# A change to a kernel

A Trainium2 kernel in raw Bass for eight cores. Each change is traced through the code before it is run; then its result is given, and at the end why.

## The inputs

From the reference program:

~~~python
D_MODEL = 1024
BATCH = 4
SEQ = 4096
DEPTH = 4
CHUNK = 64
N_A_LAYERS = DEPTH // 2
N_B_LAYERS = DEPTH - N_A_LAYERS
GMLP_BLOCK = 128
GMLP_WIDTH = D_MODEL
GMLP_GROUPS = 8
GMLP_GROUP_DIM = GMLP_WIDTH // GMLP_GROUPS
ATTN_HEADS = 16
HEAD_DIM = D_MODEL // ATTN_HEADS
LEFT_CHUNKS = 8
BAND_CHUNKS = LEFT_CHUNKS + 1
BAND = BAND_CHUNKS * CHUNK
REL_CLIP = 256
FFN_HIDDEN = 4 * D_MODEL
RMS_EPS = 1e-6
LN_EPS = 1e-5
NEG_INF = -1e30
def setup_inputs(seed: int = 0) -> dict:
    key = jax.random.key(seed)
    ks = jax.random.split(key, 16)
    nrm = jax.random.normal
    D, W, G, H = D_MODEL, GMLP_WIDTH, GMLP_GROUPS, ATTN_HEADS
    return {
        "x": nrm(ks[0], (BATCH, SEQ, D), jnp.float32),
        "norm_g": 1.0 + 0.1 * nrm(ks[1], (DEPTH, 4, D), jnp.float32),
        "a_w_in": nrm(ks[2], (N_A_LAYERS, D, 2 * W), jnp.float32) * D ** -0.5,
        "a_ln_g": 1.0 + 0.1 * nrm(ks[3], (N_A_LAYERS, W), jnp.float32),
        "a_ln_b": 0.02 * nrm(ks[4], (N_A_LAYERS, W), jnp.float32),
        "a_w_s": nrm(ks[5], (N_A_LAYERS, G, GMLP_BLOCK, GMLP_BLOCK), jnp.float32) * GMLP_BLOCK ** -0.5,
        "a_b_s": 1.0 + 0.1 * nrm(ks[6], (N_A_LAYERS, G, GMLP_BLOCK), jnp.float32),
        "a_w_out": nrm(ks[7], (N_A_LAYERS, W, D), jnp.float32) * W ** -0.5,
        "kv_norm_g": 1.0 + 0.1 * nrm(ks[8], (D,), jnp.float32),
        "w_k": nrm(ks[9], (D, D), jnp.float32) * D ** -0.5,
        "w_v": nrm(ks[10], (D, D), jnp.float32) * D ** -0.5,
        "b_w_q": nrm(ks[11], (N_B_LAYERS, D, D), jnp.float32) * D ** -0.5,
        "b_rel_bias": 0.5 * nrm(ks[12], (N_B_LAYERS, H, 2 * REL_CLIP + 1), jnp.float32),
        "b_w_o": nrm(ks[13], (N_B_LAYERS, D, D), jnp.float32) * D ** -0.5,
        "w_up": nrm(ks[14], (DEPTH, D, FFN_HIDDEN), jnp.float32) * D ** -0.5,
        "w_down": nrm(ks[15], (DEPTH, FFN_HIDDEN, D), jnp.float32) * FFN_HIDDEN ** -0.5,
    }
~~~

## The kernel

This version passes the check below. Parts that the changes do not touch are left out, as marked.

~~~python
from contextlib import ExitStack
import numpy as np
import concourse.bass as bass
import concourse.mybir as mybir
from concourse.bass_utils import run_bass_kernel_spmd
F32 = mybir.dt.float32
BF16 = mybir.dt.bfloat16
I32 = mybir.dt.int32
AF = mybir.ActivationFunctionType
ALU = mybir.AluOpType
FSLOTS = 3
MSLOTS = 2
RMS_EPS = 1e-6
LN_EPS = 1e-5
MASK = -1e30
HIGH = 3.0e38
TAIL = 2
SLOTS = [
    (None, [("load", 0), ("A", 0, 0)]),
    ((0, 0, 0), [("load", 1), ("A", 1, 0)]),
    ((1, 0, 0), [("A", 0, 1)]),
    ((0, 1, 0), [("A", 1, 1)]),
# ... lines 23 to 41 left out
TILES = [(0, 1, 2, 3), (0, 1), (2, 3)]
# ... lines 43 to 52 left out
    for half in range(2):
# ... lines 54 to 59 left out
def prenorm_steps(norm):
    tiles = TILES[norm[3]]
    for t in tiles:
        yield 0.7, ("psq", norm, t)
    yield 0.5, ("pchain", norm, tiles[0], len(tiles))
    yield 0.9, ("phs", norm, tiles[0])
    for i, t in enumerate(tiles[1:]):
        yield (0.1 if i else 0.7), ("phs", norm, t)
        yield 0.6, ("ptr", norm, tiles[i])
    yield 0.7, ("ptr", norm, tiles[-1])
def postmlp_steps(g, l, p):
    yield 1.0, ("fchain", g, l, p)
    for t in TILES[p]:
        yield 0.7, ("fadd", g, l, p, t)
def join_steps(g, l, p, alone=False):
    norm = ("m", g, l, p)
    tiles = TILES[p]
    if alone:
        yield 0.0, ("gate", g, l, p, 0)
    for t in tiles:
        if alone:
            if t < 3:
                yield 0.0, ("gate", g, l, p, t + 1)
            yield 0.0, ("out", g, l, p, t)
        elif l < 2:
            yield (1.0 if t else 2.0), ("gate", g, l, p, t)
            yield 1.6, ("out", g, l, p, t)
        else:
            yield 1.0, ("out", g, l, p, t)
        yield 0.0, ("msq", g, l, p, t)
        yield 0.5, ("mmul", g, l, p, t)
        yield 0.0, ("mchain", g, l, p, t)
        yield 0.0, ("madd", g, l, p, t)
        if t > tiles[0]:
            yield 0.3, ("psq", norm, t - 1)
        if t == tiles[0] + 2:
            yield 0.3, ("pchain", norm, tiles[0], 2)
    if len(tiles) == 4:
        yield 0.3, ("phs", norm, 0)
        yield 0.3, ("phs", norm, 1)
    yield 0.7, ("psq", norm, tiles[-1])
    yield 0.7, ("pchain", norm, tiles[-2], 2)
    if len(tiles) == 4:
        yield 0.3, ("ptr", norm, 0)
    yield 0.3, ("phs", norm, tiles[-2])
    if len(tiles) == 4:
        yield 0.3, ("ptr", norm, 1)
    yield 0.3, ("phs", norm, tiles[-1])
    yield 0.5, ("ptr", norm, tiles[-2])
    yield 0.7, ("ptr", norm, tiles[-1])
def mixer_steps(parts, alone):
    for part in parts:
        kind, g = part[0], part[1]
        if kind == "store":
            yield from postmlp_steps(g, 3, part[2])
            for t in TILES[part[2]]:
                yield 0.0, ("store", g, part[2], t)
        if kind == "load":
            if g != 2:
                for t in range(4):
                    yield 0.0, ("x", g, t)
            if g > 2:
                yield 4.5, ("landing", g)
            yield from prenorm_steps(("x", g, 0, 0))
        if kind == "A":
            l = part[2]
            yield 0.0, ("mgain", g, l, 0)
            yield 0.0, ("lngain", g, l)
            if l == 1:
                yield from postmlp_steps(g, 0, 0)
                yield from prenorm_steps(("f", g, 0, 0))
            for half in range(2):
                for t in range(4):
                    yield 0.8, ("v", g, l, half, t)
                    if half == 1:
                        yield 0.0, ("bn", g, l, t)
            yield 0.0, ("lnchain", g, l)
            for c in range(8):
                yield 1.0, ("u", g, l, c)
                if c % 2:
                    yield 0.0, ("lnid", g, l, c // 2)
            yield 0.0, ("bsrow", g, l)
            for t in range(4):
                yield 0.5, ("lnadd", g, l, t)
            yield from join_steps(g, l, 0, alone)
        if kind == "KV":
            yield from postmlp_steps(g, 1, 0)
            yield from prenorm_steps(("f", g, 1, 0))
            if g == 0:
                for t in range(4):
                    yield 0.0, ("x", 2, t)
            for c in range(8):
                yield 0.35, ("k", g, c)
            for half in range(2):
                for t in range(4):
                    yield 0.35, ("vv", g, half, t)
        if kind == "B":
            l, p = part[2:]
            tiles = TILES[p]
            nt = len(tiles)
            items = 16 * nt
            yield 0.0, ("mgain", g, l, p)
            for h in range(2):
                yield 0.0, ("bias", g, l, p, h)
            if l == 3:
                yield from postmlp_steps(g, 2, p)
                yield from prenorm_steps(("f", g, 2, p))
            for c in range(8):
                yield 0.35, ("q", g, l, p, c)
            for n in range(items + 3):
                if n < items:
# ... lines 171 to 185 left out
def steps():
    for mlp, parts in SLOTS:
# ... lines 188 to 194 left out
        at, done = 0.0, 0
# ... lines 196 to 201 left out
        for piece in left[done:]:
            yield from piece
def tcol(t):
    return slice(t * 128, (t + 1) * 128)
def columns(p):
    return slice(TILES[p][0] * 128, TILES[p][-1] * 128 + 128)
def item(p, n):
    return n // len(TILES[p]), TILES[p][n % len(TILES[p])]
def gains_of(norm):
    kind, g, l, p = norm
    if kind == "x":
        return 0, None
    if kind == "m":
        return (l * 4 + 2) * 8, None
    if l == 1:
        return 128, (64 if g >= 1 else None)
    return (l + 1) * 32, None
class Mark:
    def __init__(self, sem, table):
        self.sem, self.table, self.n = sem, table, 0
    def tick(self, *event):
        self.n += 1
        self.table[event] = self.n
        return self.sem, 1
    def at(self, *event):
        return self.sem, self.table.get(event, 1)
def build_program():
    tables = {}
    emit(bass.Bass("TRN2", target_bir_lowering=False, dynamic_dma_scratch_size=4096), tables)
    nc = bass.Bass("TRN2", target_bir_lowering=False, dynamic_dma_scratch_size=4096)
    emit(nc, tables)
    mybir.codegen_inst_isa_subclasses(nc)
    return nc
def emit(nc, tables):
    def dram(name, shape, kind="ExternalInput", dt=F32):
        return nc.dram_tensor(name, list(shape), dt, kind=kind).ap()
# ... lines 238 to 244 left out
    lnb_d = dram("a_ln_b", [2, 1024])
    wsT_d = dram("wsT", [2, 128, 1024])
    bs_d = dram("bs", [2, 1024])
    wout_d = dram("a_w_out", [2, 2, 128, 4096])
# ... lines 249 to 256 left out
    def sb(name, shape, dt):
        return nc.alloc_sbuf_tensor(name, list(shape), dt)
    hcur = [sb(f"hcur{i}", [128, 4, 1024], F32) for i in range(2)]
    KT = [sb(f"KT{i}", [128, 8, 512], BF16) for i in range(2)]
    VA = [sb(f"VA{i}", [128, 4, 1024], BF16) for i in range(2)]
    hidT = sb("hidT", [128, 32, 512], BF16)
    hnT = [sb(f"hnT{i}", [128, 8, 512], BF16) for i in range(2)]
    vF = sb("vF", [128, 4, 1024], F32)
    uT = sb("uT", [128, 8, 512], BF16)
    rtmp = [sb(f"rtmp{i}", [128, 512], BF16) for i in range(2)]
    hs = [sb(f"hs{i}", [128, 1024], BF16) for i in range(4)]
    gb = [sb(f"gb{i}", [128, 1024], F32) for i in range(2)]
    wsT = sb("wsTs", [128, 2, 8, 128], BF16)
    L = sb("L", [128, 4160], F32)
    gT = sb("gTs", [128, 136], F32)
    stat = sb("stat", [128, 224], F32)
    lnstat = [sb(f"lnstat{i}", [128, 12], F32) for i in range(4)]
    ident = sb("identb", [128, 128], BF16)
    ones_row = sb("ones_row", [128, 128], BF16)
    hmrow = sb("hmrow", [128, 512], BF16)
    fslots = [sb(f"fslot{i}", [128, 8, 512], BF16) for i in range(FSLOTS)]
    mslots = [sb(f"mslot{i}", [128, 8, 512], BF16) for i in range(MSLOTS)]
    stage = hidT[:, 0:16, :].rearrange("p j t -> p (j t)").bitcast(F32)
    vflat = vF[:, :, :].rearrange("p t d -> p (t d)")
    qT = vflat[:, 0:2048].bitcast(BF16).rearrange("p (c t) -> p c t", c=8)
    ob = vflat[:, 2048:4096].bitcast(BF16).rearrange("p (t d) -> p t d", t=4)
    raw1 = vflat[:, 0:2048].rearrange("p (t d) -> p t d", t=4)
    otmp = vflat[:, 2048:4096].rearrange("p (i d) -> p i d", i=2)
    lnt = [L[:, 0:1024], L[:, 1024:2048]]
    bstage = L[:, 2048:3072]
    bsrow = L[:, 3072:3584].bitcast(BF16)
    sbias = [L[:, i * 640:(i + 1) * 640] for i in range(2)]
    bias = [L[:, 1280 + i * 640:1280 + (i + 1) * 640] for i in range(2)]
    P = [L[:, 2560 + i * 320:2560 + (i + 1) * 320].bitcast(BF16) for i in range(3)]
    PT = [L[:, 3520 + i * 320:3520 + (i + 1) * 320].bitcast(BF16) for i in range(2)]
    def raw0(lane, t):
        return hnT[lane][:, :, tcol(t)].bitcast(F32)
    def q_odd(g, l):
        return hnT[g % 2] if l == 2 else uT
    def vn(lane, t):
        return hnT[lane][:, 2 * t:2 * t + 2, :].rearrange("p c t -> p (c t)")
    PS = nc.alloc_psum_tensor("PS", [128, 4096], F32)
    def bank(b):
        return PS[:, b * 512:(b + 1) * 512]
    def bankT(b):
        return bank(b).bitcast(BF16).rearrange("p (c t) -> p c t", c=8)
    pair45, pair67 = PS[:, 2048:3072], PS[:, 3072:4096]
    scores = PS[:, 2048:2688]
    c_mlp, c_pre, c_ln = stat[:, 0:32], stat[:, 32:64], stat[:, 128:160]
    c_join = [stat[:, 64 + 8 * t:72 + 8 * t] for t in range(4)]
    c_mid = [stat[:, 96 + 16 * i:112 + 16 * i] for i in range(2)]
    c_max, c_sum, c_rec = stat[:, 160:164], stat[:, 168:184], stat[:, 184:200]
    c_q = [stat[:, 200:201], stat[:, 201:202]]
    def pre_cols(norm, t):
        if norm[0] == "m":
            return c_mid[t // 2], t % 2, 2, t // 2 * 2
        return c_pre, t, 4, TILES[norm[3]][0]
    fplan, mplan = [], []
    mlps, mixers, norms = [], [], []
    for step in steps():
# ... lines 317 to 333 left out
    def weights(kind, l, *s):
        if kind == "down":
            return wdn_d[l, 4 * s[0] + s[1]]
        w = {"up": wup_d, "in": win_d, "out": wout_d}[kind][l] if kind in ("up", "in", "out") else \
            {"q": wq_d, "o": wo_d}[kind][l - 2] if kind in ("q", "o") else {"k": wk_d, "v": wv_d}[kind]
        return w[s[0]]
# ... lines 340 to 342 left out
    f_keep = nc.dram_tensor("f_keep", [len(f_kept), 128, 4096], BF16, kind="Internal").ap()
    m_keep = nc.dram_tensor("m_keep", [len(m_kept), 128, 4096], BF16, kind="Internal").ap()
# ... lines 345 to 356 left out
    after = {s: t for mine in turns for s, t in zip(mine, mine[1:])}
    def weights_of(s):
        return weights(*(fplan if s[0] == "f" else mplan)[s[1]])
    def kept(s):
        return f_keep[f_kept.index(fplan[s[1]])] if s[0] == "f" else m_keep[m_kept.index(mplan[s[1]])]
    def place(s):
        return places[place_of[s]]
    def flat(s):
        return place(s).rearrange("p a b -> p (a b)")
    def released(step):
        name, at = step[0], step[1:]
        return (name == "up" and at[3] % 4 == 3 and at[4] == 1) or (name == "down" and at[5:] == (TILES[at[2]][-1], 1)) or \
            (name in ("v", "vv") and at[-1] == 3) or (name in ("u", "k", "q") and at[-1] % 4 == 3) or \
            (name == "out" and at[3] == TILES[at[2]][-1])
# ... lines 371 to 373 left out
        mine = [norm for norm in norms if t in TILES[norm[3]]]
        hs_before.update({(norm, t): last for norm, last in zip(mine[1:], mine)})
    mlp_before = dict(zip(mlps[1:], mlps))
    mixer_before = dict(zip(mixers[1:], mixers))
    gmlps = [m[:2] for m in mixers if m[1] < 2]
    gmlp_before = dict(zip(gmlps[1:], gmlps))
    with ExitStack() as es:
        def sem(name):
            return es.enter_context(nc.semaphore(name))
        def mark(name):
            return Mark(sem(name), tables.setdefault(name, {}))
        m_cast = [sem(f"cast_in{i}") for i in range(len(places))]
        m_back = [sem(f"copy_in{i}") for i in range(len(places))]
        m_stored = [sem(f"kept{i}") for i in range(len(places))]
        m_x = [[sem(f"x_in{i}{t}") for t in range(4)] for i in range(2)]
        m_out = [[sem(f"out{i}{t}") for t in range(4)] for i in range(2)]
        m_gb = [sem("gb0_in"), sem("gb1_in")]
        m_ln = [sem("lng_in"), sem("lnb_in")]
        m_bs = sem("bs_in")
        m_bias = [sem("bias0_in"), sem("bias1_in")]
        m_gT, m_id, m_hm = sem("gT_in"), sem("id_in"), sem("hm_in")
        m_ws = [sem("ws0_in"), sem("ws1_in")]
        p_up, p_down, p_tr = mark("pe_up"), mark("pe_down"), mark("pe_tr")
        p_v, p_u, p_gate, p_out = mark("pe_v"), mark("pe_u"), mark("pe_gate"), mark("pe_out")
        p_k, p_vv, p_q = mark("pe_k"), mark("pe_vv"), mark("pe_q")
        p_S, p_T, p_PV, p_oT = mark("pe_S"), mark("pe_T"), mark("pe_PV"), mark("pe_oT")
        a_set = mark("act_set")
        a_relu, a_fsq = mark("act_relu"), mark("act_fsq")
        a_psq, a_hs, a_msq = mark("act_psq"), mark("act_hs"), mark("act_msq")
        a_v, a_u, a_ln, a_bs = mark("act_v"), mark("act_u"), mark("act_ln"), mark("act_bs")
        a_k, a_vv, a_q = mark("act_k"), mark("act_vv"), mark("act_q")
        a_exp, a_oT = mark("act_exp"), mark("act_oT")
        d_set, d_self = mark("dve_set"), mark("dve_self")
        d_sqr, d_raw, d_rs, d_fadd, d_hn = mark("dve_sqr"), mark("dve_raw"), mark("dve_rs"), mark("dve_fadd"), mark("dve_hn")
        d_hq = mark("dve_hq")
        d_vn, d_gate, d_mul, d_madd = mark("dve_vn"), mark("dve_gate"), mark("dve_mul"), mark("dve_madd")
        d_sb, d_PT, d_on = mark("dve_sb"), mark("dve_PT"), mark("dve_on")
        block = es.enter_context(nc.Block())
        def arrived(s):
            i = place_of[s]
            mine = turns[i][:turns[i].index(s) + 1]
            casts = sum(first[t] for t in mine)
            return (m_cast[i], 16 * casts) if first[s] else (m_back[i], 16 * (len(mine) - casts))
        def stored(s):
            i = place_of[s]
            return m_stored[i], 16 * sum(first[t] for t in turns[i][:turns[i].index(s) + 1])
        def last_product(step):
            name, at = step[0], step[1:]
            mark = {"up": p_up, "down": p_down, "v": p_v, "vv": p_vv, "u": p_u, "k": p_k, "q": p_q, "out": p_out}[name]
            return mark.at(*(at[:4] if name == "up" else at[:6] if name == "down" else at))
        @block.sync
        def _(sp):
            used = {"f": 0, "m": 0}
            done = {"f": 0, "m": 0}
            def keep(kind):
                s = kind, used[kind]
                used[kind] += 1
                if first[s]:
                    sp.wait_ge(*arrived(s))
                    sp.dma_start(out=kept(s), in_=flat(s)).then_inc(m_stored[place_of[s]], 16)
            def load(kind, step):
                s = kind, done[kind]
                done[kind] += 1
                if s in after and not first[after[s]]:
                    sp.wait_ge(*last_product(step))
                    if first[s]:
                        sp.wait_ge(*stored(s))
                    sp.dma_start(out=flat(after[s]), in_=kept(after[s])).then_inc(m_back[place_of[s]], 16)
            out_done = {}
            for step in steps():
# ... lines 444 to 491 left out
                if name == "lngain":
# ... lines 493 to 496 left out
                    sp.dma_start(out=lnt[1], in_=lnb_d[l:l + 1, :].partition_broadcast(128)).then_inc(m_ln[1], 16)
                    sp.dma_start(out=bstage, in_=bs_d[l:l + 1, :].partition_broadcast(128)).then_inc(m_bs, 16)
                if name == "bias":
                    g, l, p, h = step[1:]
# ... lines 501 to 513 left out
            def cast(s):
                pool.dma_start(out=flat(s), in_=weights_of(s)).then_inc(m_cast[place_of[s]], 16)
            def load(kind, step):
                s = kind, done[kind]
                done[kind] += 1
                if s in after and first[after[s]]:
                    pool.wait_ge(*last_product(step))
                    if first[s]:
                        pool.wait_ge(*stored(s))
                    cast(after[s])
# ... lines 524 to 538 left out
        def _(pe):
            f = m = 0
            held = {}
            def take_f():
                nonlocal f
                pe.wait_ge(*arrived(("f", f)))
                f += 1
                return place(("f", f - 1))
            def take_m():
                nonlocal m
                pe.wait_ge(*arrived(("m", m)))
                m += 1
                return place(("m", m - 1))
            def mm8(out, lhs, rhs):
                for kc in range(8):
                    i = pe.matmul(out, lhsT=lhs(kc), rhs=rhs(kc), start=(kc == 0), stop=(kc == 7))
                return i
            pe.wait_ge(*a_set.at("ident"))
            pe.wait_ge(*d_set.at("start"))
            for step in steps():
                name, at = step[0], step[1:]
                if name == "up":
# ... lines 561 to 572 left out
                    for kc in range(4 * part, 4 * part + 4):
                        i = pe.matmul(bank(j % 4)[:, cols], lhsT=wf[:, kc, tcol(j % 4)], rhs=hnT[g % 2][:, kc, cols], start=(kc == 0), stop=(kc == 7))
                    if part:
                        i.then_inc(*p_up.tick(g, l, p, j))
                if name == "down":
# ... lines 578 to 587 left out
                    for kk in range(4 * part, 4 * part + 4):
                        i = pe.matmul(bank(t), lhsT=hidT[:, 8 * s + kk, tcol(t)], rhs=wf[:, kk, :],
                                      start=(s == 0 and kk == 0), stop=(s == 3 and kk == 7))
                    if part:
                        i.then_inc(*p_down.tick(g, l, p, half, s, t))
                if name == "ptr":
# ... lines 594 to 601 left out
                            pe.wait_ge(*d_hn.at(norm_before[norm], TILES[norm_before[norm][3]][-1]))
                        else:
                            pe.wait_ge(*a_vv.at(0, 1, t))
                    for c in range(8):
                        i = pe.transpose(out=bankT(b)[:, c, :], in_=hs[t][:, tcol(c)], identity=ident[:, :])
                    i.then_inc(*p_tr.tick(*at))
                if name == "v":
                    g, l, half, t = at
                    if t == 0:
                        w = take_m()
                    if half == 0:
                        pe.wait_ge(*d_hn.at(("f", g, 0, 0) if l else ("x", g, 0, 0), t))
                    else:
                        pe.wait_ge(*a_v.at(g, l, 0, t))
                    mm8(bank(4 + t), lambda kc: hnT[g % 2][:, kc, tcol(t)], lambda kc: w[:, kc, :]).then_inc(*p_v.tick(*at))
                if name == "u":
                    g, l, c = at
                    if c % 4 == 0:
                        w = take_m()
                    if c < 4:
                        pe.wait_ge(*a_v.at(g, l, 1, c))
                    else:
                        pe.wait_ge(*a_u.at(g, l, c - 4))
                    mm8(bank(4 + c % 4), lambda kc: w[:, kc, tcol(c % 4)], lambda kc: hnT[g % 2][:, kc, :]).then_inc(*p_u.tick(*at))
                if name == "gate":
                    g, l, p, t = at
                    if t == 0:
                        pe.wait_ge(*a_u.at(g, l, 7))
                        pe.wait_ge(*a_set.at("ws", l))
                        pe.wait_ge(*a_bs.at(g, l))
                    else:
                        pe.wait_ge(*d_gate.at(g, l, t - 1))
                    pe.wait_ge(*d_vn.at(g, l, t))
                    for half in range(2):
                        pe.matmul(bank(4 + half), lhsT=ones_row[:, :], rhs=bsrow[:, half * 512:(half + 1) * 512], start=True, stop=False)
                        for g4 in range(4):
                            gi = 4 * half + g4
                            i = pe.matmul(bank(4 + half)[:, tcol(g4)], lhsT=vn(g % 2, t)[:, tcol(gi)], rhs=wsT[:, l, gi, :], start=False, stop=(g4 == 3))
                    i.then_inc(*p_gate.tick(*at))
                if name == "out":
                    g, l, p, t = at
                    if t == TILES[p][0]:
                        wA, wB = take_m(), take_m()
                        if l >= 2:
                            pe.wait_ge(*d_on.at(g, l, p, 2 * len(TILES[p]) - 1))
                    else:
                        pe.wait_ge(*d_mul.at(g, l, p, t - 1))
                    if l < 2:
                        pe.wait_ge(*d_gate.at(g, l, t))
                    else:
                        pe.wait_ge(*a_oT.at(g, l, p, t))
                    mm8(bank(6), lambda kc: uT[:, kc, tcol(t)], lambda kc: wA[:, kc, :])
                    mm8(bank(7), lambda kc: uT[:, kc, tcol(t)], lambda kc: wB[:, kc, :]).then_inc(*p_out.tick(*at))
                if name == "k":
                    g, c = at
                    if c % 4 == 0:
                        w = take_m()
                    if c == 0:
                        pe.wait_ge(*d_hn.at(("f", g, 1, 0), 3))
                    if c > 3:
                        pe.wait_ge(*a_k.at(g, c - 4))
                    elif g > 0:
                        pe.wait_ge(*d_hq.at(g, c))
                    mm8(bank(4 + c % 4), lambda kc: w[:, kc, tcol(c % 4)], lambda kc: hnT[g % 2][:, kc, :]).then_inc(*p_k.tick(*at))
                if name == "vv":
                    g, half, t = at
                    if t == 0:
# ... lines 669 to 671 left out
                    else:
                        pe.wait_ge(*a_vv.at(g, 0, t))
                    mm8(bank(4 + t), lambda kc: hnT[g % 2][:, kc, tcol(t)], lambda kc: w[:, kc, :]).then_inc(*p_vv.tick(*at))
                if name == "q":
                    g, l, p, c = at
                    src = uT if l == 2 else hnT[g % 2]
                    if c % 4 == 0:
                        w = take_m()
# ... lines 680 to 686 left out
                    else:
                        pe.wait_ge(*d_hn.at(("f", g, 2, p), TILES[p][-1]))
                    mm8(bank(4 + c % 4)[:, columns(p)], lambda kc: w[:, kc, tcol(c % 4)], lambda kc: src[:, kc, columns(p)]).then_inc(*p_q.tick(*at))
                if name == "S":
                    g, l, p, n = at
                    h, ti = item(p, n)
                    q = (q_odd(g, l) if h % 2 else qT)[:, h // 2, tcol(ti)]
                    before, here = KT[(g - 1) % 2][:, h // 2, :], KT[g % 2][:, h // 2, :]
                    old = (4 - ti) * 128
# ... lines 696 to 700 left out
                    if g == 1:
                        pe.matmul(scores[:, 0:old], lhsT=ones_row[:, :], rhs=hmrow[:, 0:old], start=True, stop=False)
                    pe.matmul(scores[:, 0:old], lhsT=q, rhs=before[:, ti * 128:512], start=(g > 1), stop=True)
                    if ti:
                        pe.matmul(scores[:, old:512], lhsT=q, rhs=here[:, 0:ti * 128], start=True, stop=True)
                    pe.matmul(scores[:, 512:640], lhsT=q, rhs=here[:, tcol(ti)], start=True, stop=True).then_inc(*p_S.tick(*at))
                if name == "T":
                    g, l, p, n = at
# ... lines 709 to 711 left out
                    for kb in range(5):
                        i = pe.transpose(out=bankT(6)[:, kb, :], in_=P[n % 3][:, tcol(kb)], identity=ident[:, :])
                    i.then_inc(*p_T.tick(*at))
                if name == "PV":
# ... lines 716 to 720 left out
                    for kb in range(5):
                        w = ti + kb
                        i = pe.matmul(bank(7)[:, n % 8 * 64:n % 8 * 64 + 64], lhsT=PT[n % 2][:, tcol(kb)],
                                      rhs=VA[(g - 1 if w < 4 else g) % 2][:, w % 4, h * 64:h * 64 + 64], start=(kb == 0), stop=(kb == 4))
                    i.then_inc(*p_PV.tick(*at))
                if name == "oT":
# ... lines 727 to 731 left out
                    for c in range(8):
                        i = pe.transpose(out=bankT(4 + t % 2)[:, c, :], in_=ob[:, t, tcol(c)], identity=ident[:, :])
                    i.then_inc(*p_oT.tick(*at))
        @block.scalar
        def _(act):
            act.wait_ge(m_id, 16)
            act.activation(out=ident[:, :], in_=stage[:, 2048:2176], func=AF.Copy).then_inc(*a_set.tick("ident"))
            loaded = [0, 0]
            for step in steps():
                name, at = step[0], step[1:]
                if name == "upread":
# ... lines 743 to 746 left out
                    elif (g, l, p) in mlp_before:
                        before = mlp_before[g, l, p]
                        act.wait_ge(*a_fsq.at(*before, 1, TILES[before[2]][-2 + j]))
                    act.activation(out=rtmp[j % 2][:, columns(p)], in_=bank(j % 4)[:, columns(p)], func=AF.Relu).then_inc(*a_relu.tick(*at))
                if name == "downread":
                    g, l, p, half, t = at
                    act.wait_ge(*p_down.at(g, l, p, half, 3, t))
                    if t - 2 in TILES[p]:
                        act.wait_ge(*a_fsq.at(g, l, p, half, t - 2))
                    elif half == 0:
                        act.wait_ge(*d_sqr.at(g, l, p, 30 + t % 2))
                    else:
                        act.wait_ge(*a_fsq.at(g, l, p, 0, TILES[p][-2 + t % 2]))
                    act.activation(out=rtmp[t % 2][:, :], in_=bank(t), func=AF.Square,
                                   accum_out=c_mlp[:, 4 * half + t:4 * half + t + 1]).then_inc(*a_fsq.tick(*at))
                if name == "psq":
                    norm, t = at
                    kind, g, l, p = norm
                    c, i, n, _ = pre_cols(norm, t)
                    if kind == "x":
                        loaded[g % 2] += t == 0
                        act.wait_ge(m_x[g % 2][t], 16 * loaded[g % 2])
                    elif kind == "f":
                        act.wait_ge(*d_fadd.at(g, l, p, t))
                    else:
                        act.wait_ge(*d_madd.at(g, l, p, t))
                    if (norm, t) in hs_before:
                        act.wait_ge(*p_tr.at(hs_before[norm, t], t))
                    act.activation(out=hs[t][:, :], in_=hcur[g % 2][:, t, :], func=AF.Square, accum_out=c[:, i:i + 1]).then_inc(*a_psq.tick(*at))
                if name == "phs":
                    norm, t = at
                    c, i, n, first = pre_cols(norm, t)
                    act.wait_ge(*d_rs.at(norm, first))
                    act.activation(out=hs[t][:, :], in_=hcur[norm[1] % 2][:, t, :], func=AF.Copy, scale=c[:, n + i:n + i + 1]).then_inc(*a_hs.tick(*at))
                if name == "bsrow":
                    g, l = at
                    if (g, l) == gmlps[0]:
                        for i in range(2):
                            act.wait_ge(*d_set.at("mask", i))
                            act.activation(out=wsT[:, i, :, :], in_=stage[:, i * 1024:(i + 1) * 1024].rearrange("p (g i) -> p g i", g=8),
                                           func=AF.Copy).then_inc(*a_set.tick("ws", i))
                        act.wait_ge(m_hm, 16)
                        act.activation(out=hmrow[0:1, :], in_=stage[0:1, 2176:2688], func=AF.Copy).then_inc(*a_set.tick("hm"))
                    act.wait_ge(m_bs, 16 * (gmlps.index((g, l)) + 1))
                    act.activation(out=bsrow, in_=bstage, func=AF.Copy).then_inc(*a_bs.tick(*at))
                if name == "v":
                    g, l, half, t = at
                    act.wait_ge(*p_v.at(*at))
                    act.activation(out=vF[:, t, half * 512:(half + 1) * 512], in_=bank(4 + t), func=AF.Gelu_apprx_tanh).then_inc(*a_v.tick(*at))
                if name == "u":
                    g, l, c = at
                    act.wait_ge(*p_u.at(*at))
                    act.activation(out=uT[:, c, :], in_=bank(4 + c % 4), func=AF.Gelu_apprx_tanh).then_inc(*a_u.tick(*at))
                if name == "lnid":
                    g, l, t = at
                    act.wait_ge(*d_rs.at("ln", g, l))
                    act.activation(out=vF[:, t, :], in_=vF[:, t, :], func=AF.Identity, scale=c_ln[:, 8 + t:9 + t],
                                   bias=c_ln[:, 12 + t:13 + t]).then_inc(*a_ln.tick(*at))
                if name == "msq":
                    g, l, p, t = at
                    act.wait_ge(*p_out.at(*at))
                    act.activation(out=hs[t][:, :], in_=pair67, func=AF.Square, accum_out=c_join[t][:, 0:1]).then_inc(*a_msq.tick(*at))
                if name == "k":
                    g, c = at
                    act.wait_ge(*p_k.at(*at))
                    if c == 0 and g < 2:
                        act.wait_ge(*stored(turns[FSLOTS + MSLOTS + 2 * g][-1]))
                    act.activation(out=KT[g % 2][:, c, :], in_=bank(4 + c % 4), func=AF.Copy).then_inc(*a_k.tick(*at))
                if name == "vv":
                    g, half, t = at
                    act.wait_ge(*p_vv.at(*at))
                    if (half, t) == (0, 0) and g < 2:
                        act.wait_ge(*stored(turns[FSLOTS + MSLOTS + 2 * g + 1][-1]))
                    act.activation(out=VA[g % 2][:, t, half * 512:(half + 1) * 512], in_=bank(4 + t), func=AF.Copy).then_inc(*a_vv.tick(*at))
                if name == "q":
                    g, l, p, c = at
                    act.wait_ge(*p_q.at(*at))
                    act.activation(out=qT[:, c, columns(p)], in_=bank(4 + c % 4)[:, columns(p)], func=AF.Copy, scale=c_q[0])
                    act.activation(out=q_odd(g, l)[:, c, columns(p)], in_=bank(4 + c % 4)[:, columns(p)], func=AF.Copy, scale=c_q[1]).then_inc(*a_q.tick(*at))
                if name == "exp":
                    g, l, p, n = at
                    act.wait_ge(*d_sb.at(*at))
                    if n > 2:
                        act.wait_ge(*p_T.at(g, l, p, n - 3))
                    act.activation(out=P[n % 3], in_=sbias[n % 2], func=AF.Exp, scale=-1.0, bias=c_max[:, n % 4:n % 4 + 1],
                                   accum_out=c_sum[:, n % 16:n % 16 + 1]).then_inc(*a_exp.tick(*at))
                if name == "oT":
                    g, l, p, t = at
                    act.wait_ge(*p_oT.at(*at))
                    act.activation(out=uT[:, :, tcol(t)], in_=bankT(4 + t % 2), func=AF.Copy).then_inc(*a_oT.tick(*at))
        @block.vector
        def _(dve):
            def step_of(instr):
                instr.then_inc(*d_self.tick(d_self.n))
                dve.wait_ge(d_self.sem, d_self.n)
            def rsqrt(x, scale, eps, out, c, *event):
                n = out.shape[-1]
                a, y, p, q = [c[:, i * n:(i + 1) * n] for i in range(4)]
                step_of(dve.tensor_scalar(out=a, in0=x, scalar1=scale, scalar2=eps, op0=ALU.mult, op1=ALU.add))
                step_of(dve.tensor_scalar(out=y.bitcast(I32), in0=a.bitcast(I32), scalar1=-0.5, scalar2=1597463007.0,
                                          op0=ALU.mult, op1=ALU.add))
                step_of(dve.tensor_tensor(out=p, in0=y, in1=y, op=ALU.mult))
                step_of(dve.scalar_tensor_tensor(out=q, in0=p, scalar=-0.5, in1=a, op0=ALU.mult, op1=ALU.mult))
                step_of(dve.scalar_tensor_tensor(out=y, in0=q, scalar=1.5, in1=y, op0=ALU.add, op1=ALU.mult))
                step_of(dve.tensor_tensor(out=p, in0=y, in1=y, op=ALU.mult))
                step_of(dve.scalar_tensor_tensor(out=q, in0=p, scalar=-0.5, in1=a, op0=ALU.mult, op1=ALU.mult))
                dve.scalar_tensor_tensor(out=out, in0=q, scalar=1.5, in1=y, op0=ALU.add, op1=ALU.mult).then_inc(*d_rs.tick(*event))
                dve.wait_ge(*d_rs.at(*event))
            dve.memset(hmrow[:, :], 0.0)
            step_of(dve.memset(ones_row[:, :], 0.0))
            dve.memset(ones_row[0:1, :], 1.0)
            step_of(dve.memset(stat[:, 200:202], 0.0))
            dve.memset(stat[0:64, 200:201], 0.125)
# ... lines 860 to 862 left out
            for step in steps():
# ... lines 864 to 868 left out
                if name == "downread":
                    g, l, p, half, t = at
                    if t == TILES[p][0] and half == 0:
                        dve.wait_ge(m_gb[1], 16 * (mlps.index((g, l, p)) + 1))
                    dve.wait_ge(*a_fsq.at(*at))
                    if half == 0:
                        dve.tensor_tensor(out=raw0(g % 2, t), in0=bank(t).rearrange("p (c x) -> p c x", c=8),
                                          in1=gb[1][:, 0:512].rearrange("p (c x) -> p c x", c=8), op=ALU.mult).then_inc(*d_raw.tick(*at))
                    else:
                        dve.tensor_tensor(out=raw1[:, t, :], in0=bank(t), in1=gb[1][:, 512:1024], op=ALU.mult).then_inc(*d_raw.tick(*at))
                if name == "fchain":
                    g, l, p = at
                    a, b = TILES[p][0], TILES[p][-1] + 1
                    dve.wait_ge(*a_fsq.at(g, l, p, 1, b - 1))
                    step_of(dve.tensor_tensor(out=c_mlp[:, 8 + a:8 + b], in0=c_mlp[:, a:b], in1=c_mlp[:, 4 + a:4 + b], op=ALU.add))
                    rsqrt(c_mlp[:, 8 + a:8 + b], 1.0 / 1024, RMS_EPS, c_mlp[:, 12 + a:12 + b], c_mlp[:, 16:32], "mlp", *at)
                if name == "fadd":
                    g, l, p, t = at
                    h, r = hcur[g % 2][:, t, :], c_mlp[:, 12 + t:13 + t]
                    dve.scalar_tensor_tensor(out=h[:, 0:512].rearrange("p (c x) -> p c x", c=8), in0=raw0(g % 2, t), scalar=r,
                                             in1=h[:, 0:512].rearrange("p (c x) -> p c x", c=8), op0=ALU.mult, op1=ALU.add)
                    dve.scalar_tensor_tensor(out=h[:, 512:1024], in0=raw1[:, t, :], scalar=r, in1=h[:, 512:1024],
                                             op0=ALU.mult, op1=ALU.add).then_inc(*d_fadd.tick(*at))
                if name == "pchain":
                    norm, t, n = at
# ... lines 894 to 896 left out
                if name == "ptr":
# ... lines 898 to 900 left out
                    dve.wait_ge(*p_tr.at(*at))
                    i = dve.tensor_tensor(out=hnT[norm[1] % 2][:, :, tcol(t)], in0=bankT(b),
                                          in1=gT[:, gain:gain + 8].unsqueeze(2).to_broadcast([128, 8, 128]), op=ALU.mult)
                    i.then_inc(*d_hn.tick(*at))
                if name == "k" and at[1] == 0 and gains_of(("f", at[0], 1, 0))[1] is not None:
                    extra = gains_of(("f", at[0], 1, 0))[1]
                    for t in range(4):
                        dve.tensor_tensor(out=uT[:, :, tcol(t)], in0=bankT(4 + t),
                                          in1=gT[:, extra:extra + 8].unsqueeze(2).to_broadcast([128, 8, 128]), op=ALU.mult).then_inc(*d_hq.tick(at[0], t))
                if name == "bn":
                    g, l, t = at
                    dve.wait_ge(*a_v.at(g, l, 1, t))
                    dve.bn_stats(out=lnstat[t][:, 0:6], in_=vF[:, t, 0:512])
                    step_of(dve.bn_stats(out=lnstat[t][:, 6:12], in_=vF[:, t, 512:1024]))
                    step_of(dve.bn_aggr(out=c_ln[:, 2 * t:2 * t + 2], in_=lnstat[t][:, 0:12]))
                if name == "lnchain":
                    if at == gmlps[0]:
                        for i in range(2):
                            dve.wait_ge(m_ws[i], 16)
                            dve.memset(stage[:, i * 1024:(i + 1) * 1024].rearrange("p (g i) -> p g i", g=8)[64:128, :, 0:64],
                                       0.0).then_inc(*d_set.tick("mask", i))
                    mv = c_ln[:, 0:8].rearrange("p (t two) -> p t two", two=2)
                    rsqrt(mv[:, :, 1], 1.0, LN_EPS, c_ln[:, 8:12], c_ln[:, 16:32], "ln var", *at)
                    dve.scalar_tensor_tensor(out=c_ln[:, 12:16], in0=mv[:, :, 0], scalar=-1.0, in1=c_ln[:, 8:12],
                                             op0=ALU.mult, op1=ALU.mult).then_inc(*d_rs.tick("ln", *at))
                if name == "lnid":
                    g, l, t = at
                    if t == 0:
                        dve.wait_ge(m_ln[0], 16 * (gmlps.index((g, l)) + 1))
                    dve.wait_ge(*a_ln.at(*at))
                    step_of(dve.tensor_tensor(out=vF[:, t, :], in0=vF[:, t, :], in1=lnt[0], op=ALU.mult))
                if name == "lnadd":
                    g, l, t = at
                    if t == 0:
                        dve.wait_ge(m_ln[1], 16 * (gmlps.index((g, l)) + 1))
                        dve.wait_ge(*p_u.at(g, l, 7))
                    dve.tensor_tensor(out=vn(g % 2, t), in0=vF[:, t, :], in1=lnt[1], op=ALU.add).then_inc(*d_vn.tick(*at))
                if name == "gate":
                    g, l, p, t = at
                    dve.wait_ge(*p_gate.at(*at))
                    if t == 0:
                        dve.wait_ge(*a_u.at(g, l, 7))
                    dve.tensor_tensor(out=uT[:, :, tcol(t)], in0=pair45.rearrange("p (g i) -> p g i", g=8),
                                      in1=uT[:, :, tcol(t)], op=ALU.mult).then_inc(*d_gate.tick(g, l, t))
                if name == "mmul":
                    g, l, p, t = at
                    if t == TILES[p][0]:
                        dve.wait_ge(m_gb[0], 16 * (mixers.index((g, l, p)) + 1))
                    if t - 2 in TILES[p]:
                        dve.wait_ge(*d_madd.at(g, l, p, t - 2))
                    dve.wait_ge(*a_msq.at(*at))
                    dve.tensor_tensor(out=otmp[:, t % 2, :], in0=pair67, in1=gb[0][:, :], op=ALU.mult).then_inc(*d_mul.tick(*at))
                if name == "mchain":
                    g, l, p, t = at
                    rsqrt(c_join[t][:, 0:1], 1.0 / 1024, RMS_EPS, c_join[t][:, 1:2], c_join[t][:, 4:8], "join", *at)
                if name == "madd":
                    g, l, p, t = at
                    h = hcur[g % 2][:, t, :]
                    dve.scalar_tensor_tensor(out=h, in0=otmp[:, t % 2, :], scalar=c_join[t][:, 1:2], in1=h,
                                             op0=ALU.mult, op1=ALU.add).then_inc(*d_madd.tick(*at))
                if name == "sb":
                    g, l, p, n = at
                    h, ti = item(p, n)
                    if ti == TILES[p][0]:
                        biases += 1
                        dve.wait_ge(m_bias[(biases - 1) % 2], 16 * ((biases - 1) // 2 + 1))
                    dve.wait_ge(*p_S.at(*at))
                    if n > 1:
                        dve.wait_ge(*a_exp.at(g, l, p, n - 2))
                    dve.tensor_tensor_reduce(out=sbias[n % 2], in0=scores, in1=bias[h % 2], scale=-1.0, scalar=HIGH,
                                             op0=ALU.add, op1=ALU.min, accum_out=c_max[:, n % 4:n % 4 + 1]).then_inc(*d_sb.tick(*at))
                if name == "T":
                    g, l, p, n = at
                    dve.wait_ge(*p_T.at(*at))
                    if n > 1:
                        dve.wait_ge(*p_PV.at(g, l, p, n - 2))
                    dve.tensor_copy(out=PT[n % 2], in_=bank(6).bitcast(BF16)[:, 0:640]).then_inc(*d_PT.tick(*at))
                if name == "on":
                    g, l, p, b = at
# ... lines 980 to 984 left out
                    dve.tensor_tensor(out=ob[:, t0:t0 + nt, b * nh * 64:(b + 1) * nh * 64].rearrange("p t (h d) -> p h t d", h=nh),
                                      in0=bank(7).rearrange("p (h t d) -> p h t d", h=nh, t=nt), in1=r, op=ALU.mult).then_inc(*d_on.tick(*at))
def prep_inputs(x, norm_g, a_w_in, a_ln_g, a_ln_b, a_w_s, a_b_s, a_w_out, kv_norm_g, w_k, w_v,
                b_w_q, b_rel_bias, b_w_o, w_up, w_down):
# ... lines 989 to 993 left out
    gT[:, 128:136] = f(kv_norm_g).reshape(8, 128).T
    wsT = f(np.asarray(a_w_s).transpose(0, 3, 1, 2).reshape(2, 128, 1024))
    bs = f(np.asarray(a_b_s).reshape(2, 1024))
    def panels(w):
        w = f(w)
        n, k, c = w.shape
        return f(w.reshape(n, k // 128, 128, c // 512, 512).transpose(0, 3, 2, 1, 4).reshape(n, c // 512, 128, k * 4))
# ... lines 1001 to 1008 left out
    shared = {
        "gT": gT, "norm_g": norm_g.reshape(16, 1024), "a_w_in": panels(a_w_in), "a_ln_g": f(a_ln_g),
        "a_ln_b": f(a_ln_b), "wsT": wsT, "bs": bs, "a_w_out": panels(a_w_out),
        "w_k": panels(w_k[None])[0], "w_v": panels(w_v[None])[0],
        "b_w_q": panels(b_w_q), "b_w_o": panels(b_w_o), "rb": rb, "w_up": panels(w_up), "w_down": f(down),
# ... lines 1014 to 1017 left out
        b, half = c // 2, c % 2
# ... lines 1019 to 1028 left out
_PROGRAM = []
def run(inputs, trace=False):
    if not _PROGRAM:
        _PROGRAM.append(build_program())
    in_maps = prep_inputs(**inputs)
    res = run_bass_kernel_spmd(_PROGRAM[0], in_maps, core_ids=list(range(8)), trace=trace)
    out = np.empty((4, 4096, 1024), np.float32)
    for c in range(8):
        b, half = c // 2, c % 2
        out[b, half * 2048:(half + 1) * 2048] = res.results[c]["out"]
    return out, res
def kernel(**inputs):
    out, _ = run(inputs)
    return out
~~~

## The check

Each version is built for the chip and then run in the instruction-level simulator with its race detector on. The run must end, and the outputs must be finite and agree with the reference within bounds. A version can fail by a data race, a semaphore race, a deadlock, NaN or inf, wrong values, a read of memory that it has not written, or a refusal by the build. The simulator fills memory that was never written with NaN and refuses most reads of bytes that still belong to an earlier tile. The race detector takes semaphore waits and drains, with what follows from them, as order. Queue order serves between TensorE's matmuls and transposes, except in the row-tile case below; on another engine it does not order a compute instruction's write after an earlier compute instruction's read, whatever the distance. It also counts as data races, when nothing orders them, two engines on one PSUM bank and 32-partition quadrant, reads included; two matmuls from different row tiles of one tiling mode into one bank and quadrant; and two Pool instructions in which different Q7 cores both read or both write the same 16 partitions, the cores being counted from each operand's start partition. A wait on an engine's compute instruction covers its earlier compute instructions. Most reads of SBUF or PSUM bytes last written under another tensor's name are refused, padding included.

## Change 1, to the kernel above

~~~diff
--- before.py
+++ after.py
@@ -138,7 +138,7 @@
                 yield 1.0, ("u", g, l, c)
                 if c % 2:
                     yield 0.0, ("lnid", g, l, c // 2)
-            yield 0.0, ("bsrow", g, l)
+            yield 0.0, ("wsconv", g, l)
             for t in range(4):
                 yield 0.5, ("lnadd", g, l, t)
             yield from join_steps(g, l, 0, alone)
@@ -284,7 +284,6 @@
     otmp = vflat[:, 2048:4096].rearrange("p (i d) -> p i d", i=2)
     lnt = [L[:, 0:1024], L[:, 1024:2048]]
     bstage = L[:, 2048:3072]
-    bsrow = L[:, 3072:3584].bitcast(BF16)
     sbias = [L[:, i * 640:(i + 1) * 640] for i in range(2)]
     bias = [L[:, 1280 + i * 640:1280 + (i + 1) * 640] for i in range(2)]
     P = [L[:, 2560 + i * 320:2560 + (i + 1) * 320].bitcast(BF16) for i in range(3)]
@@ -400,12 +399,12 @@
         a_set = mark("act_set")
         a_relu, a_fsq = mark("act_relu"), mark("act_fsq")
         a_psq, a_hs, a_msq = mark("act_psq"), mark("act_hs"), mark("act_msq")
-        a_v, a_u, a_ln, a_bs = mark("act_v"), mark("act_u"), mark("act_ln"), mark("act_bs")
+        a_v, a_u, a_ln = mark("act_v"), mark("act_u"), mark("act_ln")
         a_k, a_vv, a_q = mark("act_k"), mark("act_vv"), mark("act_q")
         a_exp, a_oT = mark("act_exp"), mark("act_oT")
         d_set, d_self = mark("dve_set"), mark("dve_self")
         d_sqr, d_raw, d_rs, d_fadd, d_hn = mark("dve_sqr"), mark("dve_raw"), mark("dve_rs"), mark("dve_fadd"), mark("dve_hn")
-        d_hq = mark("dve_hq")
+        d_hq, d_biased = mark("dve_hq"), mark("dve_biased")
         d_vn, d_gate, d_mul, d_madd = mark("dve_vn"), mark("dve_gate"), mark("dve_mul"), mark("dve_madd")
         d_sb, d_PT, d_on = mark("dve_sb"), mark("dve_PT"), mark("dve_on")
         block = es.enter_context(nc.Block())
@@ -628,15 +627,11 @@
                     if t == 0:
                         pe.wait_ge(*a_u.at(g, l, 7))
                         pe.wait_ge(*a_set.at("ws", l))
-                        pe.wait_ge(*a_bs.at(g, l))
-                    else:
-                        pe.wait_ge(*d_gate.at(g, l, t - 1))
+                    else:
+                        pe.wait_ge(*d_biased.at(g, l, t - 1))
                     pe.wait_ge(*d_vn.at(g, l, t))
-                    for half in range(2):
-                        pe.matmul(bank(4 + half), lhsT=ones_row[:, :], rhs=bsrow[:, half * 512:(half + 1) * 512], start=True, stop=False)
-                        for g4 in range(4):
-                            gi = 4 * half + g4
-                            i = pe.matmul(bank(4 + half)[:, tcol(g4)], lhsT=vn(g % 2, t)[:, tcol(gi)], rhs=wsT[:, l, gi, :], start=False, stop=(g4 == 3))
+                    for gi in range(8):
+                        i = pe.matmul(pair45[:, tcol(gi)], lhsT=vn(g % 2, t)[:, tcol(gi)], rhs=wsT[:, l, gi, :], start=True, stop=True)
                     i.then_inc(*p_gate.tick(*at))
                 if name == "out":
                     g, l, p, t = at
@@ -778,7 +773,7 @@
                     c, i, n, first = pre_cols(norm, t)
                     act.wait_ge(*d_rs.at(norm, first))
                     act.activation(out=hs[t][:, :], in_=hcur[norm[1] % 2][:, t, :], func=AF.Copy, scale=c[:, n + i:n + i + 1]).then_inc(*a_hs.tick(*at))
-                if name == "bsrow":
+                if name == "wsconv":
                     g, l = at
                     if (g, l) == gmlps[0]:
                         for i in range(2):
@@ -787,8 +782,6 @@
                                            func=AF.Copy).then_inc(*a_set.tick("ws", i))
                         act.wait_ge(m_hm, 16)
                         act.activation(out=hmrow[0:1, :], in_=stage[0:1, 2176:2688], func=AF.Copy).then_inc(*a_set.tick("hm"))
-                    act.wait_ge(m_bs, 16 * (gmlps.index((g, l)) + 1))
-                    act.activation(out=bsrow, in_=bstage, func=AF.Copy).then_inc(*a_bs.tick(*at))
                 if name == "v":
                     g, l, half, t = at
                     act.wait_ge(*p_v.at(*at))
@@ -940,7 +933,13 @@
                     dve.wait_ge(*p_gate.at(*at))
                     if t == 0:
                         dve.wait_ge(*a_u.at(g, l, 7))
-                    dve.tensor_tensor(out=uT[:, :, tcol(t)], in0=pair45.rearrange("p (g i) -> p g i", g=8),
+                    if t == 0:
+                        dve.wait_ge(m_bs, 16 * (gmlps.index((g, l)) + 1))
+                    if t - 2 in TILES[p]:
+                        dve.wait_ge(*d_madd.at(g, l, p, t - 2))
+                    dve.tensor_tensor(out=vF[:, t, :], in0=pair45, in1=bstage, op=ALU.add).then_inc(*d_biased.tick(g, l, t))
+                    dve.wait_ge(*d_biased.at(g, l, t))
+                    dve.tensor_tensor(out=uT[:, :, tcol(t)], in0=vF[:, t, :].rearrange("p (g i) -> p g i", g=8),
                                       in1=uT[:, :, tcol(t)], op=ALU.mult).then_inc(*d_gate.tick(g, l, t))
                 if name == "mmul":
                     g, l, p, t = at
~~~

### Trace

1. The hunks in order:
   - `mixer_steps`: step `bsrow` is renamed `wsconv`, same place.
   - Views: `bsrow` (L 3072:3584) goes; `bstage` (L 2048:3072) stays.
   - Marks: `a_bs` removed, `d_biased` added.
   - PE `gate`: the `a_bs` wait goes; the `d_gate(t-1)` wait becomes `d_biased(t-1)`; the ones-row matmul goes; eight matmuls into `pair45` (banks 4, 5), each `start=True, stop=True`.
   - ACT: the step keeps the `wsT` and `hmrow` conversions and loses the `m_bs` wait and bf16 copy.
   - DVE `gate`: waits on `m_bs` and `d_madd(t-2)`, an add into `vF[:, t, :]`, a wait, then the multiply into `uT`.

2. Rename. The ACT branch tests `name == "wsconv"`, and the generator yields `("wsconv", g, l)`. PE still waits for `a_set.at("ws", l)`, ticked in that branch for the first entry of `gmlps`. No printed line still uses `a_bs` or `bsrow`. Lines 317-333 and 493-496 are left out, so a use there cannot be excluded by reading.

3. Does dropping `a_bs` lose something besides the row? It also implied that earlier ACT work was finished. `a_u(g, l, 7)` still covers the last reads of banks 4 to 7 by the `u` activations, and `d_vn(g, l, t)` covers the stationary operand. `wsT` has its own wait. The `hmrow` conversion precedes all attention activations on ACT; the S waits at 696-700 are unseen.

4. Matmuls. For gi=0..3 the columns are 0:512 of `pair45`, bank 4; for gi=4..7 bank 5; none straddles. Might the second `start=True` ruin the first result? The Trainium skill's PSUM page says that `first_mm` clears the written-bits of the whole bank and not the data. Each column block is complete after one matmul and nothing accumulates later, so all eight results stand.

5. Bias layout. Formerly row 0 of `ones_row` is one and the rest zero, so every partition received `bs[gi*128 + i]` in column gi*128+i. Now `bs_d[l:l + 1, :].partition_broadcast(128)` puts the same 1024 values on every partition of `bstage`, and the add is columnwise. The values agree, now in fp32.

6. Operands. The add takes one PSUM input of [128,1024] and one SBUF input, output SBUF fp32; `mmul` has the same two-bank form. The multiply has `vF` viewed as [128,8,128] fp32 and `uT` [128,8,128] bf16, both starting at partition 0: one start quadrant, so the hang condition for two SBUF inputs does not arise. The read after write on `vF` is held by `dve.wait_ge(*d_biased.at(g, l, t))`.

7. Bank reuse. At t=0 PE waits for `a_u(7)`. At t=1 it waits for `d_biased(g,l,0)`, ticked by the sole DVE read of banks 4 and 5. At t=3 it waits for `d_biased(g,l,2)`. The multiply no longer reads PSUM, so PE may run beside it. `out` still waits for `d_gate(t)` before reading `uT`; t=0 through 3 are separate columns.

8. `m_bs`. One DMA per `lngain`, +16; DVE waits for 16*(k+1) at t=0. Could increment k+1 meet wait k? `mgain` precedes `lngain` in every A part, and it reloads the single `gb[0]`, which must follow the previous mixer's last `mmul`. Its wait lies in lines left out; the overwrite of `gb[0]` needs it. That `mmul` comes after the gate of t=3 on DVE, hence after wait k.

9. The same chain decides the longer life of `bstage`. It is now read until gate t=3, while L 2048:2560 is also part of `bias[1]` and L 2560:3072 part of `P`. The `bias` DMA follows `mgain` of its B part on SP, so it is behind `d_mul` of the previous mixer, by the same argument. `P` is written by ACT after `d_sb`, and a wait on a DVE instruction covers its earlier ones. The next `bstage` DMA is likewise behind `mgain`.

10. `vF` as a destination. Before gate t the row holds layernorm output, last read by `lnadd(t)`. `lnadd(t)` ticks `d_vn(t)`, PE waits for it before gate t, and DVE waits for `p_gate(t)`: the overwrite is ordered for t=0 to 3.

11. `otmp` is `vF` rows 2 and 3. Gate 2 writes row 2, which is `otmp[0]`; its last reader is `madd(0)`, waited for by `d_madd(g, l, p, 0)`. Gate 3 writes row 3, `otmp[1]`, and waits for `madd(1)`. Can these waits point forward on DVE? With `alone`, the order is gate0, gate1, out0 ... madd0, gate2, out1 ... madd1, gate3; without it, gate2 follows madd1. Both are behind their target, so no cycle.

12. The reverse direction: `mmul(2)` overwrites row 2 after gate 2's multiply reads it. `mmul(2)` waits for `a_msq(2)`, which waits for `p_out(2)`, which waits for `d_gate(2)`. Row 3 runs alike. `mmul(0)` and `mmul(1)` write rows 2 and 3 before gates 2 and 3 respectively, consumed by `madd` first.

13. `raw1` is rows 0 and 1, and belongs to the MLP interleaved with this mixer. Rows 0 and 1 used to be free after `lnadd`; now gates 0 and 1 write them. Could `downread` half 1 come between? It needs `p_down(..., 1, 3, t)`, the last quarter-step of the second half, so the very end of the MLP. By printed weights for load plus A, about 43 in all, gate 0 stands near 26 and gate 1 near 31, roughly 70 per cent. Half-1 downreads fall near 94 per cent if the spread is even; lines 188-201, which spread them, are left out. For ordering, each `mchain` after its gate has `step_of` waits on `d_self`, covering both gate reads before such a `raw1` write. The previous slot's `raw1` is consumed by `fadd` before `v` writes `vF`.

14. Next users of `vF`. The next A's `v` waits through PE for `d_hn`, a later DVE tick, so the gate reads are covered. `qT` is written after PE products that depend on later DVE marks too, though lines 680-686 are unseen.

15. Weighing: no certain fault was found. The riskiest new access is the bias add into `vF` rows shared with `otmp` and `raw1`; `dve.wait_ge(*d_madd.at(g, l, p, t - 2))` closes the first, and the late position of half-1 downreads with the `mchain` waits closes the second. Remaining risk sits in the unseen SP waits and interleaving. The forecast is a pass.

Verdict before the run: it passes the check (chance of passing: 83 in 100).

### Result

The version passed the check. It also gave the right result on a Trainium2 chip.

## Why change 1 passed

A near version failed with a data race:

~~~text
RaceCondition: Single-core race (core 0)
WRITE(vF) without proper synchronization with prior op READ(vF) which is DVE instruction #63, but this WRITE is only synchronized with DVE instructions through #62.
Prior Instruction I-33549 : DVE TensorScalarPtr out=[dt.float32@hcur0_set:[[4096, 128], [1, 1024]]] in=[dt.float32@vF_set+2048:[[4096, 128], [1, 1024]], dt.float32@stat_set+65:[[224, 128], [1, 1]], dt.float32@hcur0_set:[[4096, 128], [1, 1024]]] op0=AluOpType.mult reverse0=False op1=AluOpType.add reverse1=False apply_transpose=False is_tensor_scalar_addr=False is_scalar_tensor_tensor=True is_tensor_tensor_scan=False negate_second_output=False  update:S[dve_madd]++1
[cut]
~~~

From that version to this one:

~~~diff
--- before.py
+++ after.py
@@ -936,4 +936,6 @@
                     if t == 0:
                         dve.wait_ge(m_bs, 16 * (gmlps.index((g, l)) + 1))
+                    if t - 2 in TILES[p]:
+                        dve.wait_ge(*d_madd.at(g, l, p, t - 2))
                     dve.tensor_tensor(out=vF[:, t, :], in0=pair45, in1=bstage, op=ALU.add).then_inc(*d_biased.tick(g, l, t))
                     dve.wait_ge(*d_biased.at(g, l, t))
~~~

The easiest place to break is the new write `dve.tensor_tensor(out=vF[:, t, :], in0=pair45, in1=bstage, ...)`. Rows 2 and 3 of `vF` are also `otmp`, so gate 2 overwrites the row that `madd` of tile 0 reads, and gate 3 the row that `madd` of tile 1 reads. What keeps it right is `dve.wait_ge(*d_madd.at(g, l, p, t - 2))`.

The near version differs only by lacking that wait. Its message names the reader: input `vF_set+2048` (row 2), scalar `stat_set+65` (tile 0's join column), update `dve_madd`, so it is `madd` of tile 0. The message names only the buffer for the writer. By the printed steps it is gate 2's add: that is the next write of row 2, and the one after it, `mmul` of tile 2, carries its own `d_madd` wait.

The rule comes from the check: on VectorE, queue order does not order a write after an earlier read. Only in the `alone` order does `madd` 0 come directly before gate 2. There the last DVE wait, in `mchain` 0, fits "through #62", with the reader #63, and the latest DVE tick behind `p_gate` for tile 2 is `d_biased` of tile 1, which is earlier. In the other order the `step_of` waits of `mchain` 1 come between.

Before the change the gate did not write `vF`, and `mmul` carried the same `d_madd` wait.

The trace in hindsight. The forecast was right. Step 11 decided it: it matched rows 2 and 3 to `otmp`, cited the `d_madd` wait, and showed that both waits point backwards in both orders.

Step 13 is false in "gate 1 near 31": by the printed weights gate 0 falls at 26.0, then 1.6, 0.5 and 1.0 put gate 1 at 29.1 of 43.0, about 68 per cent.

Step 10 is false for rows 2 and 3. In both orders `mmul` of tiles 0 and 1 writes them before gates 2 and 3, so they no longer hold layernorm output and their last reader is `madd` of tile t - 2, not `lnadd(t)`; the chain through `d_vn` and `p_gate` does not cover that reader, and step 11 supplies the wait that does.

Step 13's 94 per cent is a guess about left-out spreading. Steps 8 and 9 rest on an unseen `gb[0]` wait, and steps 3 and 14 name unseen waits too. The pass settles these for the simulator's schedule, and step 2's doubt about leftover uses of the removed names; the chip run separately gave right values.

To carry over. When an intermediate is moved into a reused buffer, list the views that alias each row and check, in every emission order, that a wait covers the last VectorE read before the new VectorE write.
